# A change to a kernel

A Trainium2 kernel in raw Bass. Each change is traced through the code before it is run; then its result is given, and at the end why.

## The inputs

From the reference program:

~~~python
D_MODEL = 1024
BATCH = 1
SEQ = 1024
DEPTH = 1
GRID_W = 64
CONV_W = 512
CONV_K = 3
N_HEADS = 8
HEAD_DIM = 64
ATTN_W = N_HEADS * HEAD_DIM
WIN_R = 8
WIN_C = 16
Q_ROWS = 8
Q_COLS = 16
K_COLS = 32
N_CBLK = GRID_W // Q_COLS
NEG_INF = -1e30
N_BRANCH = 2
PROJ_W = 3 * CONV_W + 3 * ATTN_W + N_BRANCH * D_MODEL
N_EXPERTS = 32
TOP_K = 4
D_EXPERT = D_MODEL
SWIGLU_ALPHA = 1.702
SWIGLU_LIMIT = 7.0
MOE_BLOCK = 128
NORM_EPS = 1e-6
kernel_name = "hybrid_shortconv_natten_moe_block"
_drawn_inputs = setup_inputs
def setup_inputs(seed: int = 0) -> dict:
    key = jax.random.key(seed)
    ks = jax.random.split(key, 20)
    f32 = jnp.float32
    nrm = lambda k, shape, scale: jax.random.normal(k, shape, f32) * scale
    L, D, E, F = DEPTH, D_MODEL, N_EXPERTS, D_EXPERT
    return {
        'x': nrm(ks[0], (BATCH, SEQ, D), 1.0),
        'norm_mix': 1.0 + nrm(ks[1], (L, D), 0.01),
        'w_in': nrm(ks[2], (L, D, PROJ_W), D ** -0.5),
        'conv_w': nrm(ks[3], (L, CONV_K, CONV_W), CONV_K ** -0.5),
        'w_out_conv': nrm(ks[4], (L, CONV_W, D), CONV_W ** -0.5),
        'q_norm': 1.0 + nrm(ks[5], (L, HEAD_DIM), 0.01),
        'k_norm': 1.0 + nrm(ks[6], (L, HEAD_DIM), 0.01),
        'rpb': nrm(ks[7], (L, N_HEADS, 2 * WIN_R - 1, 2 * WIN_C - 1), 0.02),
        'w_out_attn': nrm(ks[8], (L, ATTN_W, D), ATTN_W ** -0.5),
        'w_o': nrm(ks[9], (L, D, D), D ** -0.5),
        'norm_ffn': 1.0 + nrm(ks[10], (L, D), 0.01),
        'w_router': nrm(ks[11], (L, D, E), D ** -0.5),
        'b_router': nrm(ks[12], (L, E), 0.01),
        'w_gate': nrm(ks[13], (L, E, D, F), D ** -0.5),
        'b_gate': nrm(ks[14], (L, E, F), 0.01),
        'w_up': nrm(ks[15], (L, E, D, F), D ** -0.5),
        'b_up': nrm(ks[16], (L, E, F), 0.01),
        'w_down': nrm(ks[17], (L, E, F, D), F ** -0.5),
        'b_down': nrm(ks[18], (L, E, D), 0.01),
    }
def setup_inputs(seed=0):
    import zlib
    import numpy as np
    out = dict(_drawn_inputs(seed))
    spreads = {}
    factors = {'q_norm': 7.264,
     'k_norm': 8.0,
     'rpb': 17.458,
     'b_gate': 8.0,
     'b_up': 21.606,
     'b_down': 8.0}
    for name, (base, spread) in spreads.items():
        noise = np.random.default_rng([zlib.crc32(name.encode()), seed]).standard_normal(out[name].shape)
        drawn = base * np.exp(spread * noise) if base else spread * noise
        out[name] = __import__('jax').numpy.asarray(drawn.astype(out[name].dtype))
    for name, factor in factors.items():
        out[name] = (out[name] * factor).astype(out[name].dtype)
    return out
~~~

## The kernel

This version passes the check below. Parts that the changes do not touch are left out, as marked.

~~~python
from contextlib import ExitStack
import numpy as np
import concourse.bass as bass
from concourse import mybir
F32 = mybir.dt.float32
F32R = mybir.dt.float32r
BF16 = mybir.dt.bfloat16
I32 = mybir.dt.int32
U32 = mybir.dt.uint32
ALU = mybir.AluOpType
ACT = mybir.ActivationFunctionType
AX = mybir.AxisListType
P = 128
D = 1024
S = 1024
KT = D // P
# ... lines 17 to 19 left out
GRID_W, ROWS = 64, S // 64
WIN_R, WIN_C = 8, 16
QR, QC = 8, 16
# ... lines 23 to 28 left out
E, TOPK = 32, 4
# ... lines 30 to 44 left out
QD = 256
QT = 32
# ... lines 47 to 83 left out
def build(nc, A, out):
    ctx = ExitStack()
    with ctx:
        def sem(name):
            return ctx.enter_context(nc.semaphore(name))
        def sb(name, shape, dt=F32, where=ctx):
            return where.enter_context(nc.sbuf_tensor(name, shape, dt))
        psum = ctx.enter_context(nc.psum_tensor("psum", [P, 8 * 512], F32))
        bank = [psum[:, 512 * i:512 * i + 512] for i in range(8)]
        h2_rows = nc.dram_tensor("h2_rows", [ROWS_OUT, D], F32).ap()
        bias_parts = nc.dram_tensor("bias_parts", [3, 3, E, D], BF16).ap()
# ... lines 95 to 101 left out
        ones_bf = sb("ones_bf", [P, P], BF16)
# ... lines 103 to 149 left out
        bias_in = vb[:, 0, 0:2, :].rearrange("p a n -> p (a n)")[:, 0:3 * QD]
        bias_rest = vb[:, 1, 0:2, :].rearrange("p a n -> p (a n)")[:, 0:3 * QD]
        bias_bf = [vb[:, 2 + i // 2, 2 * (i % 2), :].bitcast(BF16)[:, 0:3 * QD] for i in range(3)]
# ... lines 153 to 169 left out
        sb("hT_place", [P, KT, S], where=front)
        lo_v = sb("lo_v", [P, 4, S], F32R, where=front)
        tiles_vk = sb("tiles_vk", [P, 2, 2, S], F32R, where=front)
        sb("vb_place", [P, KT, S], where=front)
        hi_vq = sb("hi_vq", [P, 4, S], F32R, where=front)
        tiles_q = sb("tiles_q", [P, 2, 2, S], F32R, where=front)
        hi_k = sb("hi_k", [P, 4, S], F32R, where=front)
        front.close()
        gates = ExitStack()
        h_parts = sb("h_parts", [P, KT, S], F32R, where=gates)
        mixed_hi = sb("mixed_hi", [P, KT, S], F32R, where=gates)
        vb_parts = sb("vb_parts", [P, KT, S], F32R, where=gates)
        yo_parts = sb("yo_parts", [P, KT, S], F32R, where=gates)
        gate_hi = sb("gate_hi", [P, 2, 2 * D], F32R, where=gates)
        merge_hi = sb("merge_hi", [P, D], F32R, where=gates)
        gates.close()
        route = ExitStack()
        sb("h2T_junk_place", [P, 4, S], where=route)
        topi_f = sb("topi_f", [P, TT, TOPK], where=route)
        oh = sb("oh", [P, TT, TOPK, E], where=route)
        negmax = sb("negmax", [P, TT], where=route)
        ev = sb("ev", [P, TT, TOPK], where=route)
        esum = sb("esum", [P, TT], where=route)
        einv = sb("einv", [P, TT], where=route)
        gk = sb("gk", [P, 2, TOPK], where=route)
        ohg = sb("ohg", [P, 2, TOPK, E], where=route)
        gsm = sb("gsm", [P, 2, 2, E], where=route)
        routed_bf = sb("routed_bf", [P, TT, E], BF16, where=route)
        rt = sb("rt", [P, TT, E], where=route)
        rt2 = sb("rt2", [P, TT, E], where=route)
        pos = sb("pos", [P, TT, E], where=route)
        count = sb("count", [P, E], where=route)
        npass = sb("npass", [P, E], where=route)
        scan = sb("scan", [P, 2, 16 + E], where=route)
        pexc = sb("pexc", [P, E], where=route)
        pass_e = sb("pass_e", [P, 4, E], where=route)
        pass_c = sb("pass_c", [P, 8], where=route)
        route.close()
        moe = ExitStack()
        xg = sb("xg", [P, D], where=moe)
        xgb = sb("xgb", [P, QD], where=moe)
        aT_hi = sb("aT_hi", [P, KT, P], F32R, where=moe)
        aT_lo = sb("aT_lo", [P, KT, P], F32R, where=moe)
        aTb = sb("aTb", [P, 2, P], where=moe)
        xTb = sb("xTb", [P, 2, P], where=moe)
        gtb = sb("gtb", [P, QD], where=moe)
        gt = sb("gt", [P, D], where=moe)
        ut = sb("ut", [P, D], where=moe)
        st = sb("st", [P, D], where=moe)
        xT_hi = sb("xT_hi", [P, KT, P], F32R, where=moe)
        xT_lo = sb("xT_lo", [P, KT, P], F32R, where=moe)
        utb = sb("utb", [P, QD], where=moe)
# ... lines 222 to 229 stand in the diff
        islot = sb("islot", [P, 12], where=moe)
        itmp = sb("itmp", [P, 4, 2], where=moe)
        gsum = sb("gsum", [P, 2], where=moe)
        idx_new = sb("idx_new", [P, 2], U32, where=moe)
        idx_cur = sb("idx_cur", [P, 2], U32, where=moe)
        gate_cur = sb("gate_cur", [P, 2], where=moe)
        rows_new = sb("rows_new", [P, 4], where=moe)
        rows_next = sb("rows_next", [P, 4], where=moe)
        rows_cur = sb("rows_cur", [P, 4], where=moe)
        warm = sb("warm", [P, 1], where=moe)
        w_hi = sb("w_hi", [P, SPLIT, CH], F32R, where=moe)
        w_lo = sb("w_lo", [P, SPLIT, CH], F32R, where=moe)
        moe.close()
        def front_tile(n):
            place = tiles_vk if n < 2 * TT else tiles_q
            return [place[:, n % 2, i, :].rearrange("p (k t) -> p k t", k=KT) for i in range(2)]
        def front_hi(it):
            return (hi_vq, hi_k, hi_vq)[it // 2][:, 2 * (it % 2):2 * (it % 2) + 2, :].rearrange("p a n -> p (a n)")
        def front_lo(it):
            return lo_v[:, 2 * it:2 * it + 2, :].rearrange("p a n -> p (a n)") if it < 2 else ring_lo[:, it % MSLOT, :]
        h_hi = [vb_parts[:, :, HALF[0]], h_parts[:, :, HALF[0]]]
        h_lo = [h_parts[:, :, HALF[0]], h_parts[:, :, HALF[1]]]
        yo_hi = [mixed_hi[:, :, HALF[1]], vb_parts[:, :, HALF[0]]]
        yo_lo = [yo_parts[:, :, HALF[0]], yo_parts[:, :, HALF[1]]]
        mixed_lo = [vb_parts[:, :, HALF[1]], yo_parts[:, :, HALF[0]]]
        wo_hi_late = vb_parts[:, :, HALF[0]]
        consts_in = sem("consts_in"); masks_in = sem("masks_in")
        tile_hi = sem("tile_hi"); tile_lo = sem("tile_lo"); front_hi_ok = sem("front_hi_ok"); front_lo_ok = sem("front_lo_ok")
        made = sem("made")
        pool_c = sem("pool_c")
        zero_out = sem("zero_out")
        x_in = [sem(f"x_in{i}") for i in range(2)]
        w_in = [sem(f"w_in{i}") for i in range(MSLOT)]
        xsq = sem("xsq"); xvar = sem("xvar"); xrs = sem("xrs"); xnorm = sem("xnorm")
        xtr = sem("xtr"); xev = sem("xev")
        proj = sem("proj")
        qsq = sem("qsq"); qred = sem("qred"); qvar = sem("qvar"); qrs = sem("qrs"); qnorm = sem("qnorm"); qtr = sem("qtr"); qev = sem("qev")
        gain_ok = sem("gain_ok"); gain_in = sem("gain_in")
        vev = sem("vev"); v_moved = sem("v_moved")
        win_in = sem("win_in"); bias_ok = sem("bias_ok")
        sc = sem("sc"); smin = sem("smin"); sexp = sem("sexp"); sinv = sem("sinv"); snorm = sem("snorm")
        ptr = sem("ptr"); pev = sem("pev"); pvd = sem("pvd"); oev = sem("oev")
        uev = sem("uev"); cmul = sem("cmul"); cconv = sem("cconv"); bmul = sem("bmul")
        mtile = sem("mtile"); msig = sem("msig"); h_hi_ok = sem("h_hi_ok"); h_lo_ok = sem("h_lo_ok"); gate_hi_ok = sem("gate_hi_ok"); gate_lo_ok = sem("gate_lo_ok"); mmul = sem("mmul"); madd = sem("madd"); mhi = sem("mhi"); mixd = sem("mixd")
        yo_hi_ok = sem("yo_hi_ok"); yo_lo_ok = sem("yo_lo_ok"); merge_hi_ok = sem("merge_hi_ok"); merge_lo_ok = sem("merge_lo_ok"); wo_hi_ok = sem("wo_hi_ok"); wo_lo_ok = sem("wo_lo_ok")
        e_mm = sem("e_mm"); xe_in = [sem(f"xe_in{i}") for i in range(2)]; e_x1 = sem("e_x1"); e_sq = sem("e_sq"); e_var = sem("e_var"); e_rs = sem("e_rs")
        e_xn = sem("e_xn"); e_tr = sem("e_tr"); e_ht = sem("e_ht"); e_lg = sem("e_lg"); e_lc = sem("e_lc"); e_mx = sem("e_mx"); e_ix = sem("e_ix")
        x1_out = [sem(f"x1_out{i}") for i in range(2)]; h2_out = [sem(f"h2_out{i}") for i in range(2)]
        f_dve = sem("f_dve"); f_nm = sem("f_nm"); f_exp = sem("f_exp"); f_pe = sem("f_pe"); f_bf = sem("f_bf"); f_gate = sem("f_gate"); f_slot = sem("f_slot"); f_col = sem("f_col"); f_row = sem("f_row"); table_ok = sem("table_ok"); f_first = sem("f_first"); f_num = sem("f_num")
        bias_ld = sem("bias_ld"); bias_dv = sem("bias_dv"); bias_st = sem("bias_st"); rows_ok = sem("rows_ok")
        g_w = [sem(f"g_w{i}") for i in range(NSLOT)]
        g_warm = sem("g_warm"); g_hi = sem("g_hi"); g_lo = sem("g_lo"); g_chunk = sem("g_chunk")
        g_bgu = sem("g_bgu"); g_bd = sem("g_bd")
        g_gu = sem("g_gu"); g_ev = sem("g_ev"); g_sig = sem("g_sig"); g_mul = sem("g_mul"); g_act = sem("g_act")
        g_atr = sem("g_atr"); g_ahi = sem("g_ahi"); g_alo = sem("g_alo"); g_d = sem("g_d"); g_y = sem("g_y")
# ... lines 285 to 303 left out
        for k2 in range(4):
            items.append([(wo[:, 2 * k2:2 * k2 + 2, :], 0, 2, D)])
# ... lines 306 to 338 left out
        def hold(e, s, value):
            e.wait_ge(s, value)
            e.sem_inc(held, 1)
        block = ctx.enter_context(nc.Block())
        @block.sync
        def _(e):
            e.dma_start(xt[0], A["x"][0:P, :]).then_inc(x_in[0], 16)
            e.dma_start(xt[1], A["x"][P:2 * P, :]).then_inc(x_in[1], 16)
            for dst, src in ((nmix[:, :], A["nmix"]), (convw[:, :], A["convw"]),
                             (gain[:, :], A["qkgain"]), (br_b[:, :], A["b_r"].to_broadcast([P, E])), (nffnc[:, :], A["nffnc"]),
                             (wr[:, :, :], A["w_r"].rearrange("(k p) n -> p k n", p=P))):
                e.dma_start(dst, src).then_inc(consts_in, 16)
# ... lines 351 to 357 left out
            for j, b in enumerate(("b_gate", "b_up", "b_down")):
                e.dma_start(bias_in[:, QD * j:QD * j + QD], A[b].rearrange("e (s n) -> (e s) n", s=4)).then_inc(bias_ld, 16)
# ... lines 360 to 365 left out
            for dst in (out, h2_rows):
                for r in (S, S + P):
                    e.dma_start(dst[r:r + P, :], zeros).then_inc(zero_out, 16)
            e.wait_ge(bias_dv, 5)
            for i in range(3):
                for j in range(3):
                    e.dma_start(bias_parts[j, i, :, :].rearrange("e (s n) -> (e s) n", s=4), bias_bf[i][:, QD * j:QD * j + QD]).then_inc(bias_st, 16)
            for n in range(4, 6):
                load_item(n)
            e.wait_ge(vev, TT)
            e.wait_ge(bias_st, 144)
            e.wait_ge(zero_out, 64)
            e.wait_ge(made, 9)
            for cb in range(4):
                for i in range(4):
                    p0 = 64 * (i % 2) + COL_BASE[cb]
                    e.dma_start(vb[32 * i:32 * i + 32, cb, :, :], vnat[p0:p0 + 32, i // 2:TT:2, :]).then_inc(v_moved, 16)
            e.wait_ge(proj, 2 * TT)
            e.dma_start(masks[:, :, :], A["masks"].rearrange("p (v n) -> p v n", v=6)).then_inc(masks_in, 16)
            for n in range(6, 10):
                load_item(n)
            for n in range(10, NI):
                load_item(n)
            wg = A["w_gate"].rearrange("e (k p) n -> p e k n", p=P)
            wu = A["w_up"].rearrange("e (k p) n -> p e k n", p=P)
            wd = A["w_down"].rearrange("e (k p) n -> p e k n", p=P)
            def load_gate_up(p, c0, k, ex):
                _, slot, _, _ = chunk_at(p, c0)
                for j, w in enumerate((wg, wu)):
                    src = w[:, bass.ds(ex, 1), k:k + 1, :].rearrange("p e k n -> p (e k n)")
                    e.dma_start(ring[:, slot, D * j:D * j + D], src).then_inc(g_w[slot], 16)
            for t in range(TT):
                if t == 0:
                    e.wait_ge(oev, pairs)
                    e.wait_ge(mixd, 16)
                    e.dma_start(gain_row, A["nffn"].to_broadcast([P, D])).then_inc(gain_in, 16)
                    e.dma_start(xe[0], A["x"][0:P, :]).then_inc(xe_in[0], 16)
                    e.dma_start(xe[1], A["x"][P:2 * P, :]).then_inc(xe_in[1], 16)
                e.wait_ge(e_x1, 2 * t + 2)
                e.dma_start(out[P * t:P * t + P, :], xe[t % 2]).then_inc(x1_out[t % 2], 16)
                if t == TT - 1:
                    e.wait_ge(e_mm, 2 * TT)
                    for k in range(2):
                        load_gate_up(0, k, k, 0)
                e.wait_ge(e_xn, t + 1)
                e.dma_start(h2_rows[P * t:P * t + P, :], xn[t % 2]).then_inc(h2_out[t % 2], 16)
                if t + 2 < TT:
                    e.wait_ge(x1_out[t % 2], 16 * (t // 2 + 1))
                    e.wait_ge(e_tr, t + 1)
                    e.dma_start(xe[t % 2], A["x"][P * (t + 2):P * (t + 3), :]).then_inc(xe_in[t % 2], 16)
            def load_down(p, c0, c, ex):
                _, slot, _, _ = chunk_at(p, c0)
                for j in range(2):
# ... lines 419 to 428 stand in the diff
            for k in range(2, MSLOT):
                load_gate_up(0, k, k, 0)
            load_bias_gu(0)
            e.wait_ge(x1_out[0], 16 * TT // 2)
            e.wait_ge(x1_out[1], 16 * TT // 2)
            e.wait_ge(h2_out[0], 16 * TT // 2)
            e.wait_ge(h2_out[1], 16 * TT // 2)
            e.wait_ge(e_tr, TT)
            e.wait_ge(g_gat, 16)
            e.wait_ge(g_gatb, 16)
            for k in range(MSLOT, NSLOT):
                load_gate_up(0, k, k, 0)
            e.wait_ge(table_ok, 1)
            n_loop = e.value_load(table[0:1, 2 * NT:2 * NT + 1], min_val=1, max_val=MAX_PASSES - 1)
            for k in range(NSLOT, GU_CHUNKS):
                room(0, k)
                load_gate_up(0, k, k, 0)
            def loads_of_pass(p):
                ex = e.value_load(table[0:1, bass.ds(p, 1)], min_val=0, max_val=E - 1)
                exn = e.value_load(table[0:1, bass.ds(p + 1, 1)], min_val=0, max_val=E - 1)
                for k in range(GU_CHUNKS):
                    room(p, 8 + k)
                    load_gate_up(p, 8 + k, k, exn)
                    if k == 6:
                        load_bias_gu(exn)
                for c in range(D_CHUNKS):
                    room(p, 16 + c)
                    load_down(p, 16 + c, c, ex)
                    if c == 0:
                        load_bias_d(ex)
            with e.Fori(0, n_loop) as p:
                loads_of_pass(p)
            loads_of_pass(n_loop)
            exl = e.value_load(table[0:1, bass.ds(n_loop + 1, 1)], min_val=0, max_val=E - 1)
            for c in range(D_CHUNKS):
                room(n_loop + 1, 8 + c)
                load_down(n_loop + 1, 8 + c, c, exl)
            hold(e, g_d, 2 * n_loop + 4)
            load_bias_d(exl)
            e.wait_ge(zero_out, 64)
            e.wait_ge(x1_out[0], 16 * TT // 2)
            e.wait_ge(x1_out[1], 16 * TT // 2)
        @block.gpsimd
        def _(e):
            e.sem_inc(g_free, 1)
            e.memset(ident[:, :], 0.0).then_inc(pool_c, 1)
            e.memset(tri_bf[:, :], 1.0).then_inc(pool_c, 1)
            e.memset(ones_bf[:, :], 1.0).then_inc(pool_c, 1)
            e.memset(half[:, :], -0.5).then_inc(pool_c, 1)
            e.memset(zero_bf[:, :], 0.0).then_inc(pool_c, 1)
            e.iota(iota_i[:, 0:P], pattern=[[1, P]], base=1, channel_multiplier=0).then_inc(pool_c, 1)
            e.iota(iota_i[:, P:PICKS], pattern=[[0, 4], [1, QT]], base=P + 1, channel_multiplier=0).then_inc(pool_c, 1)
# ... lines 481 to 540 left out
            def pick_tokens(n, many=TT):
                hold(e, g_col, n)
                hold(e, g_imm, n)
                for t in range(many):
                    e.tensor_scalar(pick[:, t, :], iota_bf[:, :], slot_col[:, t, :], None, ALU.is_equal).then_inc(g_pick, 1)
            def gather(n, first):
                hold(e, g_rows, n + 1)
                if not first:
                    hold(e, g_xtr, n)
                e.indirect_dma_start(out=xg[:, :], out_offset=None, in_=h2_rows,
                                     in_offset=bass.IndirectOffsetOnAxis(ap=idx_new[:, 0:1], axis=0)).then_inc(g_gat, 16)
                e.indirect_dma_start(out=xgb[:, :], out_offset=None, in_=h2_quarters,
                                     in_offset=bass.IndirectOffsetOnAxis(ap=idx_new[:, 1:2], axis=0)).then_inc(g_gatb, 16)
            def scatter(n1):
                hold(e, g_y, 2 * n1 + 2)
                e.indirect_dma_start(out=out, out_offset=bass.IndirectOffsetOnAxis(ap=idx_cur[:, 0:1], axis=0),
                                     in_=ys[:, :], in_offset=None, compute_op=ALU.add).then_inc(g_sc, 16)
                e.indirect_dma_start(out=out_quarters, out_offset=bass.IndirectOffsetOnAxis(ap=idx_cur[:, 1:2], axis=0),
                                     in_=ysb[:, :], in_offset=None, compute_op=ALU.add).then_inc(g_scb, 16)
            def scattered(n):
                hold(e, g_sc, 16 * n)
                hold(e, g_scb, 16 * n)
# ... lines 563 to 580 left out
            hold(e, g_y, 2 * n_loop + 5)
            e.indirect_dma_start(out=out_quarters, out_offset=bass.IndirectOffsetOnAxis(ap=idx_cur[:, 1:2], axis=0),
                                 in_=ysb[:, :], in_offset=None, compute_op=ALU.add).then_inc(g_scb, 16)
            hold(e, g_y, 2 * n_loop + 6)
            e.indirect_dma_start(out=out, out_offset=bass.IndirectOffsetOnAxis(ap=idx_cur[:, 0:1], axis=0),
# ... lines 586 to 588 left out
        def _(e):
# ... lines 590 to 619 left out
            def transposed(n):
# ... lines 621 to 625 left out
                else:
                    for i in range(2):
                        rb, r = (2 * t + i) // QR, (2 * t + i) % QR
                        dst = qkT[:, 4:8, 512 * rb:512 * rb + 512].rearrange("p h (b q) -> p h b q", b=4)[:, :, :, QC * r:QC * r + QC]
                        ins = e.activation(dst, src[:, :, GRID_W * i:GRID_W * i + GRID_W].rearrange("p h (b c) -> p h b c", b=4),
# ... lines 631 to 680 left out
            def round_merge_weights(n):
# ... lines 682 to 684 left out
                e.activation(merge_hi[:, :], ring[:, (IT_MERGE + 2 * n + 1) % MSLOT, 0:D], ACT.Copy).then_inc(merge_hi_ok, 1)
# ... lines 686 to 760 left out
            def sigmoid(n, hb):
                hold(e, g_ev, 2 * n + 1)
# ... lines 763 to 765 left out
            def act_rows(n, hb, at, at_b, hi=aT_hi, small=aTb):
                hold(e, g_atr, n + 1)
# ... lines 768 to 771 left out
            def y_out(n1, hb):
                e.wait_ge(g_free, n1 + 1)
                e.wait_ge(g_shift, n1 + 1)
                e.wait_ge(g_d, 2 * n1 + 1)
                e.activation(ys[:, 0:512], bank[4][:, :], ACT.Copy, scale=gate_cur[:, 0:1]).then_inc(g_y, 1)
                with e.If(hb > 0):
                    e.activation(ysb[:, :], bank[7][:, 0:QD], ACT.Copy, scale=gate_cur[:, 1:2])
                e.wait_ge(g_d, 2 * n1 + 2)
                e.activation(ys[:, 512:D], bank[5][:, :], ACT.Copy, scale=gate_cur[:, 0:1]).then_inc(g_y, 1)
# ... lines 781 to 795 left out
            with e.Fori(0, n_loop) as p:
                e.wait_ge(g_warm, 1 + p)
                e.activation(warm[:, :], half[:, 0:1], ACT.Sigmoid).then_inc(g_warm, 1)
                hb = e.value_load(table[0:1, bass.ds(p + NT, 1)], min_val=0, max_val=1)
                hbn = e.value_load(table[0:1, bass.ds(p + (NT + 1), 1)], min_val=0, max_val=1)
                round_weights(p, 8 + 2, False)
                with e.If(p > 0):
                    hbl = e.value_load(table[0:1, bass.ds(p + (NT - 1), 1)], min_val=0, max_val=1)
# ... lines 804 to 816 left out
            hbl = e.value_load(table[0:1, bass.ds(n_loop + (NT - 1), 1)], min_val=0, max_val=1)
            hbm = e.value_load(table[0:1, bass.ds(n_loop + NT, 1)], min_val=0, max_val=1)
            hbe = e.value_load(table[0:1, bass.ds(n_loop + (NT + 1), 1)], min_val=0, max_val=1)
# ... lines 820 to 836 left out
            hold(e, g_d, 2 * n_loop + 5)
            with e.If(hbe > 0):
                e.activation(ysb[:, :], bank[2][:, 0:QD], ACT.Copy, scale=gate_cur[:, 1:2])
            e.activation(ys[:, 0:512], bank[3][:, :], ACT.Copy, scale=gate_cur[:, 0:1]).then_inc(g_y, 1)
            e.wait_ge(g_d, 2 * n_loop + 6)
            e.activation(ys[:, 512:D], bank[6][:, :], ACT.Copy, scale=gate_cur[:, 0:1]).then_inc(g_y, 1)
        @block.vector
        def _(e):
            def x_norm(t):
                e.wait_ge(xsq, t + 1)
                e.tensor_scalar(var[:, t:t + 1], ss[:, t:t + 1], 1.0 / D, EPS, ALU.mult, ALU.add).then_inc(xvar, 1)
# ... lines 848 to 860 left out
            def row_terms():
                e.wait_ge(made, 6)
                for i in range(3):
                    e.tensor_scalar(quarter[:, i:i + 1], dum[:, 0:1], float(DUMMY + QT * (i + 1)), None, ALU.is_ge).then_inc(rows_ok, 1)
# ... lines 865 to 872 left out
                e.scalar_tensor_tensor(out=row_base[:, 1:2], in0=quarter[:, 3:4], scalar=float(-QT), in1=dum[:, 0:1], op0=ALU.mult, op1=ALU.add).then_inc(rows_ok, 1)
# ... lines 874 to 946 left out
            def attn_out(n):
# ... lines 948 to 951 left out
                dst = oT[:, hp, :].rearrange("p (r c) -> p r c", c=GRID_W)
                e.tensor_copy(dst[:, QR * rb:QR * rb + QR, QC * cb:QC * cb + QC],
# ... lines 954 to 1005 left out
            def rest_of_merge_weights(n):
                e.wait_ge(merge_hi_ok, n + 1)
                s = (IT_MERGE + 2 * n + 1) % MSLOT
                e.tensor_tensor(ring_lo[:, s, 0:D], ring[:, s, 0:D], merge_hi[:, :].bitcast(F32), ALU.subtract).then_inc(merge_lo_ok, 1)
# ... lines 1010 to 1101 left out
            for t in range(TT):
# ... lines 1103 to 1113 left out
                e.tensor_scalar(var[:, t:t + 1], ss[:, t:t + 1], 1.0 / D, EPS, ALU.mult, ALU.add).then_inc(e_var, 1)
# ... lines 1115 to 1172 left out
            def slots_of(n, ex):
# ... lines 1174 to 1176 left out
                e.tensor_scalar(slot_col[:, :, :], slot_of[:, :, bass.ds(ex, 1)], base[:, 0:1], None, ALU.add).then_inc(g_col, 1)
            def evacuate(n, hb):
                hold(e, g_gu, 2 * n + 1)
                with e.If(hb > 0):
                    e.tensor_scalar(gtb[:, :], bank[6][:, 0:QD], LIMIT, None, ALU.min)
                    e.tensor_scalar(utb[:, :], bank[6][:, QD:2 * QD], LIMIT, -LIMIT, ALU.min, ALU.max)
                e.tensor_scalar(gt[:, :], psum[:, 0:D], LIMIT, None, ALU.min).then_inc(g_ev, 1)
                e.wait_ge(g_gu, 2 * n + 2)
                e.tensor_scalar(ut[:, :], psum[:, D:2 * D], LIMIT, -LIMIT, ALU.min, ALU.max).then_inc(g_ev, 1)
            def swiglu(n, hb):
                hold(e, g_sig, n + 1)
# ... lines 1188 to 1190 left out
                hold(e, g_mul, n + 1)
# ... lines 1192 to 1287 left out
            with e.Fori(0, n_loop) as p:
                hb = e.value_load(table[0:1, bass.ds(p + NT, 1)], min_val=0, max_val=1)
                hbn = e.value_load(table[0:1, bass.ds(p + (NT + 1), 1)], min_val=0, max_val=1)
                exn = e.value_load(table[0:1, bass.ds(p + 3, 1)], min_val=0, max_val=E - 1)
# ... lines 1292 to 1310 left out
            hbm = e.value_load(table[0:1, bass.ds(n_loop + NT, 1)], min_val=0, max_val=1)
            hbe = e.value_load(table[0:1, bass.ds(n_loop + (NT + 1), 1)], min_val=0, max_val=1)
# ... lines 1313 to 1333 left out
        def _(e):
            e.sem_inc(g_d, 2)
# ... lines 1336 to 1443 left out
            def parts(dst, w_up, w_rest, up, rest, start, stop):
                e.matmul(dst, w_up, up, start=start, stop=False)
                e.matmul(dst, w_up, rest, start=False, stop=False)
                return e.matmul(dst, w_rest, up, start=False, stop=stop)
# ... lines 1448 to 1489 left out
            def router(t):
# ... lines 1491 to 1493 left out
                dst = bank[6][:, E * (t % 2):E * (t % 2) + E]
                for k in range(KT):
                    ins = e.matmul(dst, h2T[t % 2][:, k, :], wr[:, k, :], start=(k == 0), stop=(k == KT - 1))
                ins.then_inc(e_lg, 1)
            def nothing(start):
                return e.matmul(bank[7][:, 0:E * TT], ones_bf[:, :], zero_bf[:, 0:1].to_broadcast([P, E * TT]), start=start, stop=not start)
            def positions(t):
# ... lines 1501 to 1503 left out
                e.matmul(bank[7][:, E * (t + 1):E * TT].rearrange("p (r e) -> p r e", e=E), ones_bf[:, :],
# ... lines 1505 to 1508 left out
            def last_positions():
                e.wait_ge(f_bf, TT)
                e.wait_ge(e_x1, 2 * TT)
                e.matmul(bank[0][:, 0:E], tri_bf[:, :], routed_bf[:, TT - 1, :], start=True, stop=True)
                e.matmul(bank[0][:, E:2 * E], ones_bf[:, :], routed_bf[:, TT - 1, :], start=True, stop=True).then_inc(f_pe, 1)
            def out_products(t, i, ks):
                for k in ks:
                    j, at = k // 2, D * (k % 2) + 512 * i
                    if t < 2:
                        e.wait_ge(wo_lo_ok, j + 1)
                    lo = mixed_lo[0][:, k, P * t:P * t + P] if t < 4 else mixed_lo[1][:, k, P * (t - 4):P * (t - 4) + P]
                    w_up = gate_hi[:, j, at:at + 512] if j < 2 else wo_hi_late[:, 2 * k - 8 + i, :]
                    w_rest = ring_lo[:, (IT_WO + j) % MSLOT, at:at + 512]
                    dst, hi = bank[2 * (t % 2) + i][:, :], mixed_hi[:, k, P * t:P * t + P]
                    e.matmul(dst, hi, w_up, start=(k == 0), stop=False)
                    e.matmul(dst, hi, w_rest, start=False, stop=False)
                    ins = e.matmul(dst, lo, w_up, start=False, stop=(k == KT - 1))
                return ins
            e.wait_ge(mmul, 30)
            e.wait_ge(mixd, 8)
            for ks in (range(4), range(4, KT)):
                for t in range(2):
                    for i in range(2):
                        ins = out_products(t, i, ks)
                        if KT - 1 in ks:
                            ins.then_inc(e_mm, 1)
            h2_transpose(0)
            router(0)
            for t in range(2, TT):
                e.wait_ge(e_x1, 2 * (t - 1))
                if t == 4:
                    e.wait_ge(mixd, 16)
                for i in range(2):
                    out_products(t, i, range(KT)).then_inc(e_mm, 1)
                    if i == 0:
                        h2_transpose(t - 1)
                router(t - 1)
                positions(t - 2)
            h2_transpose(TT - 1)
            router(TT - 1)
            positions(TT - 2)
            last_positions()
            def first_sums(c0, at):
                for b in range(2):
                    for t in range(TT):
                        ins = e.matmul(bank[6][:, at + 3 * b:at + 3 * b + 3], pick[:, t, P * b:P * b + P], rows_bf[:, t, 0, c0:c0 + 3],
                                       start=(t == 0), stop=(t == TT - 1))
                return ins
            e.wait_ge(g_pick, TT)
            first_sums(0, 0).then_inc(f_num, 1)
            e.wait_ge(f_gate, TT // 2)
            first_sums(3, 8).then_inc(g_imm, 1)
            def pass_rows():
# ... lines 1562 to 1568 stand in the diff
                for b in range(2):
                    for t in range(TT):
                        ins = e.matmul(bank[at][:, 6 * b:6 * b + 6], pick[:, t, P * b:P * b + P],
                                       rows_bf[:, t, bass.ds(ex, 1), :].rearrange("p e c -> p (e c)"), start=(t == 0), stop=(t == TT - 1))
                ins.then_inc(g_imm, 1)
            def rows_transpose(n, at, at_b):
                e.wait_ge(g_gat, 16 * n + 16)
                e.wait_ge(g_gatb, 16 * n + 16)
                if at == 0:
                    e.wait_ge(g_ev, 2 * n)
                for k in range(KT):
                    e.transpose(bank[at + k // 4][:, P * (k % 4):P * (k % 4) + P], xg[:, P * k:P * k + P], ident[:, :])
                for i in range(2):
                    ins = e.transpose(bank[at_b][:, P * i:P * i + P], xgb[:, P * i:P * i + P], ident[:, :])
                ins.then_inc(g_xtr, 1)
            def product(dst, hi, lo, w_up, w_rest, start, stop):
                e.matmul(dst, hi, w_up, start=start, stop=False)
                e.matmul(dst, hi, w_rest, start=False, stop=False)
                return e.matmul(dst, lo, w_up, start=False, stop=stop)
            def gate_up(p, c0, k, extra, hi=xT_hi, lo=xT_lo, small=xTb, halves=False):
                at, _, hs, _ = chunk_at(p, c0)
                e.wait_ge(g_lo, at + 1)
                for kb in extra:
                    pair = ring[:, (c0 + kb - k) % NSLOT, :].rearrange("p (g n) -> p g n", g=2)
                    for j in range(4):
                        e.matmul(bank[6][QT * j:QT * j + QT, :].rearrange("p (g n) -> p g n", g=2), small[:, kb % 2, QT * (kb // 2):QT * (kb // 2) + QT],
                                 pair[:, :, QD * j:QD * j + QD], start=(kb == 0), stop=False)
                for i in range(4):
                    if halves and i == 2:
                        e.wait_ge(g_ev, 2 * p + 2)
                    if hi is aT_hi and k == 0 and i == 3:
                        e.wait_ge(table_ok, 1)
                    ins = product(bank[i][:, :], hi[:, k, :], lo[:, k, :], w_hi[:, hs, 512 * i:512 * i + 512], w_lo[:, hs, 512 * i:512 * i + 512],
# ... lines 1602 to 1614 stand in the diff
                e.wait_ge(g_act, n + 1)
                hold(e, g_y, 2 * n + 2)
                with e.If(hb > 0):
                    for i in range(2):
                        e.transpose(bank[at_b][:, P * i:P * i + P], utb[:, P * i:P * i + P], ident[:, :])
                for k in range(KT):
                    ins = e.transpose(bank[at + k // 4][:, P * (k % 4):P * (k % 4) + P], ut[:, P * k:P * k + P], ident[:, :])
                ins.then_inc(g_atr, 1)
            def down(p, c0, c, b):
                at, slot, hs, _ = chunk_at(p, c0)
                e.wait_ge(g_lo, at + 1)
                if b:
                    for k in (2 * c, 2 * c + 1):
                        off = D * (k % 2)
                        for j in range(4):
                            e.matmul(bank[7][QT * j:QT * j + QT, 0:QD], aTb[:, k % 2, QT * (k // 2):QT * (k // 2) + QT],
                                     ring[:, slot, off + QD * j:off + QD * j + QD], start=(k == 0), stop=False)
                for k in (2 * c, 2 * c + 1):
                    for h in range(2):
                        at0 = D * (k % 2) + 512 * h
# ... lines 1635 to 1646 stand in the diff
            hb0 = e.value_load(first_b[0:1, 0:1], min_val=0, max_val=1)
            def first_gate_up(b):
                rows_transpose(0, 4, 7)
                pass_rows()
                e.wait_ge(g_copy, 1)
                for k in range(GU_CHUNKS):
                    if k % 4 == 0:
                        e.wait_ge(g_xlo, 1 + k // 4)
                    gate_up(0, k, k, (k,) if b else (), aT_hi, aT_lo, aTb)
                    if k == 2:
                        ex1 = e.value_load(table[0:1, 1:2], min_val=0, max_val=E - 1)
                        slot_rows(1, ex1, 7)
                    if k == 6:
                        rows_transpose(1, 4, 7)
                gate_up_bias(0, b)
            with e.If(hb0 > 0):
                first_gate_up(True)
            with e.If(hb0 < 1):
                first_gate_up(False)
            n_loop = e.value_load(table[0:1, 2 * NT:2 * NT + 1], min_val=1, max_val=MAX_PASSES - 1)
            ex2 = e.value_load(table[0:1, 2:3], min_val=0, max_val=E - 1)
            e.wait_ge(g_xhi, 4)
            slot_rows(2, ex2, 7)
            with e.Fori(0, n_loop) as p:
                e.wait_ge(g_ev, 2 * p + 1)
                e.wait_ge(g_xlo, 2 * p + 4)
                gate_up(p, 8, 0, (), halves=True)
                hbn = e.value_load(table[0:1, bass.ds(p + (NT + 1), 1)], min_val=0, max_val=1)
                hb = e.value_load(table[0:1, bass.ds(p + NT, 1)], min_val=0, max_val=1)
                ex3 = e.value_load(table[0:1, bass.ds(p + 3, 1)], min_val=0, max_val=E - 1)
                hold(e, g_rows, p + 3)
                def gate_up_first(b):
                    for k in range(1, 4):
                        gate_up(p, 8 + k, k, extra_of(k, b))
                def gate_up_rest(b):
                    for k in range(4, GU_CHUNKS):
                        gate_up(p, 8 + k, k, extra_of(k, b))
                    gate_up_bias(p + 1, b)
                def down_all(b):
                    for c in range(D_CHUNKS):
                        down(p, 16 + c, c, b)
                        if c == 1:
                            rows_transpose(p + 2, 0, 2)
                        if c == 2:
                            slot_rows(p + 3, ex3, 6)
                    down_bias(p, b)
                with e.If(hbn > 0):
                    gate_up_first(True)
                with e.If(hbn < 1):
                    gate_up_first(False)
                act_transpose(p, hb, 4, 7)
                with e.If(hbn > 0):
                    gate_up_rest(True)
                with e.If(hbn < 1):
                    gate_up_rest(False)
                e.wait_ge(g_alo, 2 * p + 2)
                with e.If(hb > 0):
                    down_all(True)
                with e.If(hb < 1):
                    down_all(False)
            hbm = e.value_load(table[0:1, bass.ds(n_loop + NT, 1)], min_val=0, max_val=1)
            hbe = e.value_load(table[0:1, bass.ds(n_loop + (NT + 1), 1)], min_val=0, max_val=1)
            def last_gate_up(ks, b):
                for k in ks:
                    gate_up(n_loop, 8 + k, k, extra_of(k, b))
                if GU_CHUNKS - 1 in ks:
                    gate_up_bias(n_loop + 1, b)
            def down_but_one(cs, b):
                for c in cs:
                    down(n_loop, 16 + c, c, b)
                if D_CHUNKS - 1 in cs:
                    down_bias(n_loop, b)
            def last_act_transpose():
                hold(e, g_act, n_loop + 2)
                with e.If(hbe > 0):
                    for i in range(2):
                        e.transpose(bank[2][:, P * i:P * i + P], utb[:, P * i:P * i + P], ident[:, :])
                for k in range(KT):
                    ins = e.transpose(bank[k // 4][:, P * (k % 4):P * (k % 4) + P], ut[:, P * k:P * k + P], ident[:, :])
                ins.then_inc(g_atr, 1)
            def last_down(b):
                for h in range(2):
                    dst = bank[3 + 3 * h][:, :]
                    for c in range(D_CHUNKS):
                        at, slot, hs, _ = chunk_at(n_loop, 20 + c)
                        if h == 0:
                            e.wait_ge(g_lo, at + 1)
                        for k in (2 * c, 2 * c + 1):
                            off = D * (k % 2)
                            if b and h == 0:
                                for j in range(4):
                                    e.matmul(bank[2][QT * j:QT * j + QT, 0:QD], xTb[:, k % 2, QT * (k // 2):QT * (k // 2) + QT],
                                             ring[:, slot, off + QD * j:off + QD * j + QD], start=(k == 0), stop=False)
# ... lines 1740 to 1750 stand in the diff
            hold(e, g_rows, n_loop + 3)
            with e.If(hbe > 0):
                last_gate_up(range(1, 4), True)
            with e.If(hbe < 1):
                last_gate_up(range(1, 4), False)
            act_transpose(n_loop, hbm, 4, 7)
            with e.If(hbe > 0):
                last_gate_up(range(4, GU_CHUNKS), True)
            with e.If(hbe < 1):
                last_gate_up(range(4, GU_CHUNKS), False)
            hold(e, g_alo, 2 * n_loop + 2)
            with e.If(hbm > 0):
                down_but_one(range(D_CHUNKS - 1), True)
            with e.If(hbm < 1):
                down_but_one(range(D_CHUNKS - 1), False)
            last_act_transpose()
            with e.If(hbm > 0):
                down_but_one((D_CHUNKS - 1,), True)
            with e.If(hbm < 1):
                down_but_one((D_CHUNKS - 1,), False)
            hold(e, g_alo, 2 * n_loop + 4)
            with e.If(hbe > 0):
                last_down(True)
            with e.If(hbe < 1):
                last_down(False)
_INPUTS = ["x", "nmix", "w_in", "convw", "w_oc", "qkgain", "windows", "w_oa", "w_o", "nffn", "nffnc", "w_r", "b_r",
           "w_gate", "b_gate", "w_up", "b_up", "w_down", "b_down"]
def kernel(**inputs):
    import concourse.bacc as _bacc
    import ml_dtypes
    from concourse.bass_utils import run_bass_kernel_spmd as _run
    arrays = {n: np.ascontiguousarray(a) for n, a in layout(inputs).items()}
    arrays["masks"] = window_masks().astype(ml_dtypes.bfloat16)
    nc = _bacc.Bacc("TRN2", target_bir_lowering=False, num_devices=1)
    aps = {n: nc.dram_tensor(f"in_{n}", arrays[n].shape, mybir.dt.from_np(arrays[n].dtype), kind="ExternalInput").ap()
           for n in _INPUTS + ["masks"]}
    out = nc.dram_tensor("out_rows", [ROWS_OUT, D], F32, kind="ExternalOutput").ap()
    build(nc, aps, out)
    r = _run(nc, [{f"in_{n}": arrays[n] for n in _INPUTS + ["masks"]}], core_ids=[0])
    return r.results[0]["out_rows"][:S].reshape(1, S, D)
~~~

## The check

Each version is built for the chip and then run in the instruction-level simulator with its race detector on. The run must end, and the outputs must be finite and agree with the reference within bounds. A version can fail by a data race, a semaphore race, a deadlock, NaN or inf, wrong values, a read of memory that it has not written, or a refusal by the build. The simulator fills memory that was never written with NaN and refuses most reads of bytes that still belong to an earlier tile.

## Change 1, to the kernel above

~~~diff
--- before.py
+++ after.py
@@ -222,8 +222,8 @@
         stb = sb("stb", [P, QD], where=moe)
         ys = sb("ys", [P, D], where=moe)
         ysb = sb("ysb", [P, QD], where=moe)
-        brow_gu = sb("brow_gu", [3, 2 * D], BF16, where=moe)
-        brow_d = sb("brow_d", [3, D], BF16, where=moe)
+        brow_gu = sb("brow_gu", [P, 512], BF16, where=moe)
+        brow_d = sb("brow_d", [P, 512], BF16, where=moe)
         pick = sb("pick", [P, TT, PICKS], BF16, where=moe)
         slot_col = sb("slot_col", [P, TT, 1], where=moe)
         base = sb("base", [P, 1], where=moe)
@@ -419,10 +419,11 @@
                     src = wd[:, bass.ds(ex, 1), 2 * c + j:2 * c + j + 1, :].rearrange("p e k n -> p (e k n)")
                     e.dma_start(ring[:, slot, D * j:D * j + D], src).then_inc(g_w[slot], 16)
             def load_bias_gu(ex):
-                e.dma_start(brow_gu[:, :].rearrange("i (j n) -> i j n", j=2),
-                            bias_parts[0:2, :, bass.ds(ex, 1), :].rearrange("j i e n -> i j (e n)")).then_inc(g_bgu, 16)
+                for i in range(4):
+                    e.dma_start(brow_gu[QT * i:QT * i + 3, :], bias_parts[i // 2, :, bass.ds(ex, 1), 512 * (i % 2):512 * (i % 2) + 512].rearrange("i e n -> i (e n)")).then_inc(g_bgu, 16)
             def load_bias_d(ex):
-                e.dma_start(brow_d[:, :], bias_parts[2, :, bass.ds(ex, 1), :].rearrange("i e n -> i (e n)")).then_inc(g_bd, 16)
+                for h in range(2):
+                    e.dma_start(brow_d[QT * h:QT * h + 3, :], bias_parts[2, :, bass.ds(ex, 1), 512 * h:512 * h + 512].rearrange("i e n -> i (e n)")).then_inc(g_bd, 16)
             def room(p, c0):
                 c = c0 - NSLOT
                 hold(e, g_chunk, 12 * p + (c + 1 + (c in PAIRED)))
@@ -1562,7 +1563,6 @@
                 e.wait_ge(f_col, 1)
                 e.matmul(bank[3][0:1, 0:P], pass_c[:, 1:2], ident[:, :], start=True, stop=True).then_inc(f_row, 1)
                 e.matmul(bank[3][0:1, P:2 * P], pass_c[:, 3:4], ident[:, :], start=True, stop=True).then_inc(f_row, 1)
-            gu_bias = brow_gu[:, :].rearrange("i (j n) -> i j n", j=2)
             def slot_rows(n, ex, at):
                 e.wait_ge(g_pick, TT * n + TT)
                 e.wait_ge(g_rows, n)
@@ -1602,13 +1602,15 @@
                                   k == 0, False)
                 ins.then_inc(g_chunk, 1)
             def gate_up_bias(n, b):
-                hold(e, g_bgu, 16 * n + 16)
+                hold(e, g_bgu, 64 * n + 64)
                 if b:
-                    for j in range(4):
-                        e.matmul(bank[6][QT * j:QT * j + QT, :].rearrange("p (g n) -> p g n", g=2), ones_bf[0:3, 0:QT],
-                                 gu_bias[:, :, QD * j:QD * j + QD], start=False, stop=True)
+                    for g in range(2):
+                        for j in range(4):
+                            r = QT * (2 * g + j // 2)
+                            e.matmul(bank[6][QT * j:QT * j + QT, QD * g:QD * g + QD], ones_bf[r:r + 3, 0:QT],
+                                     brow_gu[r:r + 3, QD * (j % 2):QD * (j % 2) + QD], start=False, stop=True)
                 for i in range(4):
-                    ins = e.matmul(bank[i][:, :], ones_bf[0:3, :], brow_gu[:, 512 * i:512 * i + 512], start=False, stop=True)
+                    ins = e.matmul(bank[i][:, :], ones_bf[QT * i:QT * i + 3, :], brow_gu[QT * i:QT * i + 3, :], start=False, stop=True)
                     if i % 2 == 1:
                         ins.then_inc(g_gu, 1)
             def act_transpose(n, hb, at, at_b):
@@ -1635,12 +1637,13 @@
                         ins = product(bank[4 + h][:, :], aT_hi[:, k, :], aT_lo[:, k, :], w_hi[:, hs, at0:at0 + 512], w_lo[:, hs, at0:at0 + 512], k == 0, False)
                 ins.then_inc(g_chunk, 1)
             def down_bias(n, b):
-                hold(e, g_bd, 16 * n + 16)
+                hold(e, g_bd, 32 * n + 32)
                 if b:
                     for j in range(4):
-                        e.matmul(bank[7][QT * j:QT * j + QT, 0:QD], ones_bf[0:3, 0:QT], brow_d[:, QD * j:QD * j + QD], start=False, stop=True)
+                        r = QT * (j // 2)
+                        e.matmul(bank[7][QT * j:QT * j + QT, 0:QD], ones_bf[r:r + 3, 0:QT], brow_d[r:r + 3, QD * (j % 2):QD * (j % 2) + QD], start=False, stop=True)
                 for h in range(2):
-                    e.matmul(bank[4 + h][:, :], ones_bf[0:3, :], brow_d[:, 512 * h:512 * h + 512], start=False, stop=True).then_inc(g_d, 1)
+                    e.matmul(bank[4 + h][:, :], ones_bf[QT * h:QT * h + 3, :], brow_d[QT * h:QT * h + 3, :], start=False, stop=True).then_inc(g_d, 1)
             def extra_of(k, b):
                 return (k - 1, k) if b and k % 2 else ()
             e.wait_ge(f_first, 1)
@@ -1740,11 +1743,12 @@
                             at0 = off + 512 * h
                             product(dst, xT_hi[:, k, :], xT_lo[:, k, :], w_hi[:, hs, at0:at0 + 512], w_lo[:, hs, at0:at0 + 512], k == 0, False)
                     if h == 0:
-                        hold(e, g_bd, 16 * n_loop + 32)
+                        hold(e, g_bd, 32 * n_loop + 64)
                         if b:
                             for j in range(4):
-                                e.matmul(bank[2][QT * j:QT * j + QT, 0:QD], ones_bf[0:3, 0:QT], brow_d[:, QD * j:QD * j + QD], start=False, stop=True)
-                    e.matmul(dst, ones_bf[0:3, :], brow_d[:, 512 * h:512 * h + 512], start=False, stop=True).then_inc(g_d, 1)
+                                r = QT * (j // 2)
+                                e.matmul(bank[2][QT * j:QT * j + QT, 0:QD], ones_bf[r:r + 3, 0:QT], brow_d[r:r + 3, QD * (j % 2):QD * (j % 2) + QD], start=False, stop=True)
+                    e.matmul(dst, ones_bf[QT * h:QT * h + 3, :], brow_d[QT * h:QT * h + 3, :], start=False, stop=True).then_inc(g_d, 1)
             e.wait_ge(g_ev, 2 * n_loop + 1)
             e.wait_ge(g_xlo, 2 * n_loop + 4)
             gate_up(n_loop, 8, 0, (), halves=True)
~~~

### Trace

1. The hunks, in order.
- Allocation: `brow_gu` goes from [3, 2048] to [P, 512] BF16, `brow_d` from [3, 1024] to [P, 512]. Every later `moe` tensor moves.
- Loads: `load_bias_gu` becomes four DMAs on `g_bgu`, to partitions 0-2, 32-34, 64-66, 96-98. `load_bias_d` becomes two on `g_bd`, to 0-2 and 32-34.
- `gu_bias` view removed.
- `gate_up_bias`: wait 64n+64; eight small matmuls into bank 6 instead of four; four large into banks 0-3 with operands at partition 32i.
- `down_bias`: wait 32n+32; four small into bank 7; two large into banks 4 and 5.
- `last_down`: wait 32·n_loop+64; small into bank 2, large into banks 3 and 6.

2. Space and placement. A small-partition tensor reserves its bytes on all partitions, so the pair took 4096+2048 bytes and now takes 1024+1024. The stack shrinks by 4096. Does the move put a `moe` tensor over something still live?
Offsets from the common start: xg 0, xgb 4096, aT_hi 5120, aT_lo 9216, aTb 13312, xTb 14336, gtb 15360, gt 16384, ut 20480, st 24576, xT_hi 28672, xT_lo 32768, utb 36864, stb 37888, ys 38912, ysb 43008, brow_gu 44032. These do not move. `brow_d` goes from 48128 to 45056, and `pick` from 50176 to 46080. `pick` is 8·256·2 = 4096 bytes, with PICKS = 256 from the two iotas. The small tensors then go from 54272 to 50176.

3. What shares those bytes. The `route` stack ends near 27296, so it is below. In `gates`, `mixed_hi` covers 32768 to 65536 with one k row per 4096 bytes. The move is exactly one k row, so a small tensor such as `warm` keeps the same token column, only of another k. `mixed_hi[:, k, ...]` for one t is read for all k inside one `out_products` group, so a write ordered after that group is ordered for either row.
`w_hi` and `w_lo` move down one row too. The sources of their first rounding come from ring loads issued after `e.wait_ge(e_mm, 2 * TT)`, which covers the last reads of `mixed_hi` and `wo_hi_late`. `brow_gu` is first loaded after the same wait on the same queue. `pick_tokens` writes `pick` behind `hold(e, g_col, n)`, late in the routing. The lines that build the small tensors are left out.

4. DMA operands. For i=0 the source is `bias_parts[0, :, ds(ex,1), 0:512]`, shape [3,1,512], folded by "i e n -> i (e n)". Does folding a size-1 `e` of stride 1024 over 512 elements hold? `load_gate_up` folds size-1 `e` and `k` whose strides are not multiples matching n's extent, and that builds. The destination is 3 partitions by 512, with partitions in dim 0. Shapes match. `bias_parts` is complete before any load: sync has `e.wait_ge(bias_st, 144)`, nine DMAs of 16.

5. Which data lands where. `brow_gu` tile i: i=0 gate 0:512, i=1 gate 512:1024, i=2 up 0:512, i=3 up 512:1024. Banks 0,1 are gate (`psum[:, 0:D]`) and banks 2,3 are up. The large matmul i uses tile i into bank i: right.
Small, g=0 j=0: r=0, columns 0:256, gate 0:256, right. g=0 j=3: r=32, columns 256:512, gate 768:1024, right. g=1 j=2: r=96, columns 0:256, up 512:768, right. `evacuate` reads gate from bank 6 columns 0:256 and up from 256:512; outputs at `QD * g` agree.
Down: h=1 takes tile 32, columns 512:1024; j=3 takes r=32, columns 256:512, that is 768:1024. Right. `last_down` follows the same map.

6. Semaphore counts. `g_bgu`: one load before the loop, n_loop in it, one in `loads_of_pass(n_loop)`, so n_loop+2 loads of 64. `gate_up_bias(0)` waits 64, pass 1 waits 128, pass n_loop+1 waits 64·n_loop+128. All are reached exactly.
`g_bd`: loads for p=0..n_loop and one final, n_loop+2 loads of 32. `down_bias(0)` waits 32, `down_bias(n_loop)` 32·n_loop+32, `last_down` 32·n_loop+64. Exact.
Can partial completions of a later load satisfy a wait? Only if load n+1 is issued before load n is consumed. Four DMAs of one load share the semaphore, but the wait asks for all four.

7. Overwrite while reading. `load_bias_gu(exn)` at k == 6 follows `room(p, 14)`, c = 14 − NSLOT, count 12p + c + 1 or + 2. The code loads chunks from NSLOT up to GU_CHUNKS separately. With NSLOT 6, c is 8 and the count is at least 9 for p=0, so `gate_up(0, 8, 0)` has completed, which follows `gate_up_bias(0)` on TensorE. Matmuls complete in program order, per the Trainium skill's TensorE page, so its reads are finished. NSLOT and PAIRED are left out; the position of the last bias read relative to `g_chunk` has not moved. For `brow_d`, the final reload waits `g_d` at 2·n_loop+4: the initial 2 plus 2(n_loop+1), so `down_bias(n_loop)` is complete.

8. Matmul operands. Contraction 3, both operands start at r in {0,32,64,96}. The TensorE page lists all four as row tile starts. `ones_bf` is [P, P], fully set by `e.memset(ones_bf[:, :], 1.0)`, and was already read over all partitions by `nothing` and `last_positions`. The brow reads stay within 3 loaded rows per tile, so no unwritten partition is touched. All are bf16 with fp32 output.

9. Accumulation. Bank 6 quadrant j was started by the kb == 0 matmul over 512 columns, and its bits are set. The g=0 matmul adds to 0:256 and g=1 to 256:512, both start=False. `stop` changes no bits, per the PSUM page. Each column gets the bias once.

10. Row tiles in one bank. Large bias: tile i into bank i, distinct banks. The preceding products use all rows, so they overlap every row tile. Small bias in bank 6: (0,0), (0,32), (32,64), (32,96), (64,0), (64,32), (96,64), (96,96). Tiles (0,0) and (64,0) both write bank 6, quadrant 0, in disjoint columns, and only three matmuls stand between them. The PSUM page says different row tiles may not access one bank at once, and that such writes can collide on the chip. No wait separates them. Bank 7 and bank 2 have r=0 then r=32 in different quadrants of one bank, weaker.
Does the check see this? It runs in the simulator; all these are TensorE instructions on one queue, completing in order. Whether the race detector treats two TensorE row tiles as unordered, the Trainium skill does not say.

11. Completion. `g_gu` is incremented after large i=1 and i=3, behind the small ones, so `evacuate` still sees bank 6 finished at 2n+1. `g_d` likewise follows bank 7's small matmuls; in `last_down` bank 2's precede the first increment.

12. Weighing. Counts, data map, placement and accumulation all close. The riskiest new access is the pair of row tiles 0 and 64 into bank 6; for the values it is closed by program-order completion, but it stays a real hazard on silicon and a possible race report. The forecast is a pass, with a bank conflict as the main alternative and a refusal of the start at partition 96 behind it.

Verdict before the run: it passes the check (chance of passing: 62 in 100).

### Result

The version failed with a data race.

~~~text
PsumBankConflict: PSUM bank conflict (core 0): PE WRITE(psum) and the earlier PE WRITE(psum) both use PSUM bank 6, partitions 0-31, and nothing orders them: the earlier instruction is PE instruction #4253 and engine PE is only synchronized with PE instructions through #4188. PSUM collision: two Tensor Engine matmuls from different row tiles (stationary operands at SBUF partitions 0 and 64, tiling mode 32x32) write the same PSUM bank quadrant (partitions 0-31 and 0-31) without ordering. The PE array runs different row tiles of one tiling mode concurrently; on trn2 this is NRT error 1004 (PSUM_COLLISION) at 4 or more fp32 columns per matmul and silently wrong sums at 1-2 columns.
Prior Instruction I-8937 :  PE Matmult out=[dt.float32@psum_set+3072:[[4096, 32], [1, 256]]] in=[dt.bfloat16@brow_gu_set:[[512, 3], [1, 256]], dt.bfloat16@ones_bf_set:[[128, 3], [1, 32]]] start_tensor_calc=False stop_tensor_calc=True tile_size=(32, 32) tile_position=(0, 0) 
Current Instruction I-8941 :  PE Matmult out=[dt.float32@psum_set+3328:[[4096, 32], [1, 256]]] in=[dt.bfloat16@brow_gu_set+32768:[[512, 3], [1, 256]], dt.bfloat16@ones_bf_set+8192:[[128, 3], [1, 32]]] start_tensor_calc=False stop_tensor_calc=True tile_size=(32, 32) tile_position=(64, 0) 
~~~

## Trying a fix

Step 10 of the trace found this fault. In `gate_up_bias` the g=0, j=0 matmul (I-8937, row tile 0, `psum_set+3072`) and the g=1, j=0 matmul (I-8941, row tile 64, `psum_set+3328`) write bank 6, partitions 0-31. A repair can order the two groups on TensorE.

~~~diff
--- before.py
+++ after.py
@@ -280,5 +280,5 @@
         g_w = [sem(f"g_w{i}") for i in range(NSLOT)]
         g_warm = sem("g_warm"); g_hi = sem("g_hi"); g_lo = sem("g_lo"); g_chunk = sem("g_chunk")
-        g_bgu = sem("g_bgu"); g_bd = sem("g_bd")
+        g_bgu = sem("g_bgu"); g_bd = sem("g_bd"); g_half = sem("g_half")
         g_gu = sem("g_gu"); g_ev = sem("g_ev"); g_sig = sem("g_sig"); g_mul = sem("g_mul"); g_act = sem("g_act")
         g_atr = sem("g_atr"); g_ahi = sem("g_ahi"); g_alo = sem("g_alo"); g_d = sem("g_d"); g_y = sem("g_y")
@@ -1604,12 +1604,18 @@
             def gate_up_bias(n, b):
                 hold(e, g_bgu, 64 * n + 64)
+                def small_bias(g):
+                    for j in range(4):
+                        r = QT * (2 * g + j // 2)
+                        e.matmul(bank[6][QT * j:QT * j + QT, QD * g:QD * g + QD], ones_bf[r:r + 3, 0:QT],
+                                 brow_gu[r:r + 3, QD * (j % 2):QD * (j % 2) + QD], start=False, stop=True)
                 if b:
-                    for g in range(2):
-                        for j in range(4):
-                            r = QT * (2 * g + j // 2)
-                            e.matmul(bank[6][QT * j:QT * j + QT, QD * g:QD * g + QD], ones_bf[r:r + 3, 0:QT],
-                                     brow_gu[r:r + 3, QD * (j % 2):QD * (j % 2) + QD], start=False, stop=True)
+                    small_bias(0)
                 for i in range(4):
                     ins = e.matmul(bank[i][:, :], ones_bf[QT * i:QT * i + 3, :], brow_gu[QT * i:QT * i + 3, :], start=False, stop=True)
+                    if i == 0:
+                        ins.then_inc(g_half, 1)
+                        if b:
+                            e.wait_ge(g_half, n + 1)
+                            small_bias(1)
                     if i % 2 == 1:
                         ins.then_inc(g_gu, 1)
~~~

Large matmul 0 increments `g_half` once per call in either branch, so `n + 1` is exact. It completes after the g=0 group, and the wait precedes the g=1 group, which still precedes the first `g_gu` increment. In banks 7 and 2 the two row tiles write different quadrants. The remaining risks are one more semaphore, the moved tensors, and a conflict in a later phase that this stop hid. A pass is more likely than not. Chance of passing: 80 in 100.

The patched version stopped with an error in the simulator.

~~~text
RuntimeError: I-8946: start=False matmul into psum outside an open accumulation group in that PSUM bank (none started, already stopped, or the data belongs to another group): missing start=True?
~~~

### A second try, on top of the first

The first fault is gone: the bank conflict no longer shows, and a fault that it hid does. The message gives only I-8946, with no bank, so tying it to a line is likely rather than certain. In `gate_up_bias`, each quadrant of bank 6 has one group, opened by the `kb == 0` matmul over 512 columns. `small_bias(0)` now writes columns 0:256 with `stop=True` and closes it. `small_bias(1)` then writes columns 256:512 with `start=False` into a stopped group. Change 1 brought this by splitting one closing matmul into two, each with `stop=True`; the wait did not. Only the g=1 matmul may close the group. `down_bias` and `last_down` write each quadrant once and close each bank once per group, so they need no repair.

~~~diff
--- before.py
+++ after.py
@@ -1608,5 +1608,5 @@
                         r = QT * (2 * g + j // 2)
                         e.matmul(bank[6][QT * j:QT * j + QT, QD * g:QD * g + QD], ones_bf[r:r + 3, 0:QT],
-                                 brow_gu[r:r + 3, QD * (j % 2):QD * (j % 2) + QD], start=False, stop=True)
+                                 brow_gu[r:r + 3, QD * (j % 2):QD * (j % 2) + QD], start=False, stop=(g == 1))
                 if b:
                     small_bias(0)
~~~

Each bank 6 quadrant keeps its group open through g=0 and closes it at g=1, ahead of the first `g_gu` increment. The stop at columns 0:256 evidently ended the group for columns 256:512 too, so the stop at 256:512 should likewise cover 0:256 when `evacuate` reads it. The risk is that the closing is tracked otherwise, or that a later phase still hides a fault. The flag changes no sums, so a pass is likely. Chance of passing: 85 in 100.

The patched version passed the check.

The run confirms that the `g_half` wait orders the g=0 group before the g=1 group, and that closing at g=1 satisfies the group check. The first try ran the wait without the flag change; the flag change was not run without the wait, and the patched version was not run on a chip. The patch cures the bank conflict. It gives up the overlap of the g=1 matmuls with the g=0 group; the wait also covers large matmul 0. No printed line shows another place to mend.

## Why change 1 failed

The rule that decides the first fault is in the message and on the PSUM page: two row tiles of one tiling mode may not write one bank quadrant unordered, and disjoint columns do not help. Before the change, every small bias matmul read `ones_bf[0:3, 0:QT]`, so all the bias writes into bank 6 came from one row tile.

A chip would be harmed: the page measured error 1004 at 4 or more columns, and these matmuls have 256 (this kernel on a chip: not run).

The second fault has its own rule, which the simulator's message gives by bank: in this kernel a matmul with `start=False` needs an accumulation group still open in its bank, on the quadrant it writes. The runs show that a `stop=True` on part of a quadrant's columns ends the group for the rest as well. Before the change, one matmul closed each quadrant over all its columns. On the chip the flag has no such effect: the PSUM page measured that `last_mm` changes nothing, so this fault lies in the check alone.

The trace in hindsight. Step 10 found the exact pair and the rule, then leaned on "all these are TensorE instructions on one queue, completing in order". Step 12 repeated that to call the values closed, although it kept the hazard on silicon and the race report as the main alternative. The TensorE page shows matmuls in different row tiles starting about 4 ns apart and running together, so ordered completion does not keep their PSUM writes apart. That settled the hazard on the chip before the run.

Step 9 noted that both halves use `start=False` and that `stop` changes no bits. That holds on the chip, but the step did not ask whether the simulator still counts the group as open after the g=0 `stop=True`. The first try kept that flag, and its run stopped there.

Step 10's weaker case, banks 7 and 2 with row tiles 0 and 32 in different quadrants, stays in the patched version, and the check accepts it. The PSUM page differs in grain there: the quoted guide says bank, the measurement says bank and quadrant.

Step 7 supposed "With NSLOT 6", a value not printed, so its count of 9 is conditional. The offsets of step 2 recount correctly.

To carry over. When matmul operands move to other start partitions, list the row tile and the output bank and quadrant of each; two different row tiles of one tiling mode on one bank quadrant need ordering, and neither queue order nor disjoint columns supplies it. When one closing matmul is split by columns within one bank quadrant, let the last part alone carry `stop=True`.
